# A change to a kernel

A Trainium2 kernel in Tile. Each change is traced through the code before it is run; then its result is given, and at the end why.

## The inputs

From the reference program:

~~~python
D_MODEL = 1024
BATCH = 1
SEQ = 256
DEPTH = 2
HEAD_DIM = 64
N_HEADS_A = D_MODEL // (2 * HEAD_DIM)
N_HEADS_B = D_MODEL // (2 * HEAD_DIM)
N_KV_B = N_HEADS_B // 4
N_HEADS_C = D_MODEL // HEAD_DIM
WINDOW_B = 128
DILATION_PAIRS = ((128, 1), (512, 4), (2048, 16))
BLOCK = 128
D_FF = 4 * D_MODEL
EPS = 1e-6
EVEN_IN_WIDTH = 3 * N_HEADS_A * HEAD_DIM + N_HEADS_B * HEAD_DIM + 2 * N_KV_B * HEAD_DIM
EVEN_MIX_WIDTH = (N_HEADS_A + N_HEADS_B) * HEAD_DIM
ODD_IN_WIDTH = 3 * N_HEADS_C * HEAD_DIM + N_HEADS_C
ODD_MIX_WIDTH = N_HEADS_C * HEAD_DIM
N_MIXERS = 2
N_ML_LAYERS = (DEPTH + 1) // 2
N_NSA_LAYERS = DEPTH // 2
RMS_EPS = 1e-6
LN_EPS = 1e-6
NEG_INF = -1e30
ML_INNER = 2 * D_MODEL
ML_HEADS = 4
ML_DH = ML_INNER // ML_HEADS
ML_CONV = 4
ML_QKV_BLK = 4
ML_NBLK = ML_INNER // ML_QKV_BLK
ML_CHUNK = 64
NSA_HEADS = 16
NSA_GROUPS = 4
NSA_HPG = NSA_HEADS // NSA_GROUPS
NSA_DK = 64
NSA_DV = 64
NSA_INNER = NSA_HEADS * NSA_DV
ROPE_DIM = NSA_DK // 4
CMP_BLOCK = 32
def setup_inputs(seed=0):
    out = dict(first_inputs(seed))
    for name, value in second_inputs(seed + 1).items():
        if name != "x":
            out[name + "_2"] = value
    return out
def setup_inputs(seed=0):
    import zlib
    import numpy as np
    out = dict(_drawn_inputs(seed))
    spreads = {}
    factors = {'g_mix': 3.781,
     'a_q_gain': 8.0,
     'a_k_gain': 8.0,
     'b_q_gain': 8.0,
     'b_k_gain': 8.0,
     'c_q_gain': 8.0,
     'c_k_gain': 8.0,
     'ml_norm_2': 3.593,
     'ml_conv_b_2': 3.734,
     'ml_ln_w_2': 8.0,
     'ml_skip_2': 8.0,
     'nsa_norm_2': 8.0,
     'nsa_b_gate_2': 29.739,
     'nsa_cmp_pe_2': 8.0,
     'final_norm_2': 25.84,
     'b_sinks': 38.913}
    for name, (base, spread) in spreads.items():
        noise = np.random.default_rng([zlib.crc32(name.encode()), seed]).standard_normal(out[name].shape)
        drawn = base * np.exp(spread * noise) if base else spread * noise
        out[name] = __import__('jax').numpy.asarray(drawn.astype(out[name].dtype))
    for name, factor in factors.items():
        out[name] = (out[name] * factor).astype(out[name].dtype)
    return out
~~~

## The kernel

This version passes the check below. Parts that the changes do not touch are left out, as marked.

~~~python
import numpy as np
import concourse.bass as bass
import concourse.tile as tile
from concourse import mybir
F32 = mybir.dt.float32
F32R = mybir.dt.float32r
I32 = mybir.dt.int32
AF = mybir.ActivationFunctionType
ALU = mybir.AluOpType
AX = mybir.AxisListType
P = 128
T = 256
KT = 8
EPS = 1e-6
BIG = 1e30
L0_A = 8
L0_IN = 9
L0_OUT = 4
L1_IN = 12
L1_OUT = 4
MLP_CH = 16
ML_IN = 16
ML_OUT = 8
class Cols:
    def __init__(self, **widths):
        self.at, n = {}, 0
        for k, w in widths.items():
            self.at[k] = (n, w)
            n += w
        self.n = n
    def __call__(self, t, k):
        o, w = self.at[k]
        return t[:, o:o + w]
    def fill(self, arrays):
        out = np.zeros((P, self.n), np.float32)
        for k, a in arrays.items():
            o, w = self.at[k]
            a = np.asarray(a, np.float32).reshape(a.shape[0], -1)
            assert a.shape[1] == w, (k, a.shape, w)
            out[:a.shape[0], o:o + w] = a
        return out
VEC = Cols(g=56, hg=6, sink=8, bf=1, cw=64, cb=16, lnw=16, skip=16, bif=8, bg=48, pe=32)
CST = Cols(ident=128, causal=256, mlmask=256, gmask=32, vmask=32, cc=32, ss=32, cmp=30, any=2,
           sel=16, cnt=1)
MLW = Cols(wq=64, wk=64, wv=64, wqr=256, wif=1536)
class Builder:
    def __init__(self, tc, aps):
        self.tc, self.nc, self.d = tc, tc.nc, aps
        self.chunk_no = 0
    def raw_chunk(self):
        w = self.ring.tile([P, 2048], F32, name="wraw", tag="wraw", bufs=3)
        self.nc.sync.dma_start(out=w, in_=self.d["w"][self.chunk_no])
        self.chunk_no += 1
        return w
    def chunk(self):
        nc = self.nc
        w = self.raw_chunk()
        hi = self.ring.tile([P, 2048], F32R, name="whi", tag="whi", bufs=3)
        lo = self.ring.tile([P, 2048], F32R, name="wlo", tag="wlo", bufs=3)
        for s in (slice(0, 1024), slice(1024, 2048)):
            nc.scalar.activation(hi[:, s], w[:, s], AF.Copy)
            nc.vector.tensor_tensor(lo[:, s], w[:, s], hi[:, s].bitcast(F32), op=ALU.subtract)
        return hi, lo
    def split(self, hi, lo, src):
        self.nc.scalar.activation(hi, src, AF.Copy)
        self.nc.vector.tensor_tensor(lo, src, hi.bitcast(F32), op=ALU.subtract)
    def gemm_tok(self, n=512):
        nc = self.nc
        ps = [self.pg.tile([P, 512], F32, name="g", tag="g") for _ in range(2)]
# ... lines 70 to 82 left out
    def gemm_small(self, hi, lo, n):
        nc = self.nc
        ps = self.pg.tile([P, 512], F32, name="g", tag="g")
# ... lines 86 to 96 left out
    def bank(self):
        return {"ps": self.pg.tile([P, 2, T], F32, name="g", tag="g"), "new": True}
    def bank_add(self, bank, w, blk, acts, last):
        nc = self.nc
        hi, lo = w
        for i, (ah, al) in enumerate(acts):
            for j in range(2):
                s = slice((blk + 2 * i + j) * P, (blk + 2 * i + j + 1) * P)
                o = bank["ps"][:, j]
                nc.tensor.matmul(o, hi[:, s], ah, start=bank["new"], stop=False)
                bank["new"] = False
                nc.tensor.matmul(o, hi[:, s], al, start=False, stop=False)
                nc.tensor.matmul(o, lo[:, s], ah, start=False, stop=last and j == 1 and i == len(acts) - 1)
    def gemm_feat(self):
        b = self.bank()
        self.bank_add(b, self.chunk(), 0, [(self.xh[:, k], self.xl[:, k]) for k in range(KT)], True)
        return b["ps"]
    def rsqrt(self, y, v):
        nc = self.nc
        n = v.shape[-1]
        t = self.small.tile([P, n], F32, name="rs_t", tag=f"rs_t{n}", bufs=2)
        nc.vector.tensor_scalar(t.bitcast(I32), v.bitcast(I32), 1, None, op0=ALU.logical_shift_right)
        nc.vector.tensor_scalar(y.bitcast(I32), t.bitcast(I32), -1.0, float(0x5F3759DF),
                                op0=ALU.mult, op1=ALU.add)
        for c in (3.0, 12.0, 768.0):
            nc.vector.tensor_tensor(t, y, y, op=ALU.mult)
            nc.vector.tensor_tensor(t, t, v, op=ALU.mult)
            nc.vector.scalar_tensor_tensor(y, t, c, y, op0=ALU.subtract, op1=ALU.mult)
        nc.vector.tensor_scalar(y, y, -1.0 / 8192.0, None, op0=ALU.mult)
    def norm_tile(self, kt, gi):
# ... lines 127 to 133 left out
        if kt == 0:
            self.acc = self.small.tile([P, T], F32, name="acc", tag="acc", bufs=1)
            nc.scalar.activation(self.acc, x, AF.Square)
        else:
            sq = self.small.tile([P, T], F32, name="sq", tag="sq", bufs=2)
            nc.scalar.activation(sq, x, AF.Square)
            nc.vector.tensor_tensor(self.acc, self.acc, sq, op=ALU.add)
    def norm_end(self, kind):
        nc = self.nc
        ps = self.pa.tile([P, 512], F32, name="a", tag="a")
        for b in range(2):
            nc.tensor.matmul(ps[:, b:b + 1], self.acc[:, b * P:(b + 1) * P], self.ones, start=True, stop=True)
        v = self.small.tile([P, 2], F32, name="nv", tag="nv", bufs=2)
        r = self.small.tile([P, 2], F32, name="nr", tag="nr", bufs=2)
        nc.vector.tensor_scalar(v, ps[:, :2], 1.0 / 1024.0, EPS, op0=ALU.mult, op1=ALU.add)
        if kind == "rsqrt":
            self.rsqrt(r, v)
        else:
            nc.vector.reciprocal(r, v)
        self.rstd = r
    def rstd_row(self, scale=1.0):
        nc = self.nc
        ps = self.pa.tile([P, 512], F32, name="a", tag="a")
        for b in range(2):
            nc.tensor.matmul(ps[:, b * P:(b + 1) * P], self.rstd[:, b:b + 1].to_broadcast([P, P]),
                             self.ident, start=True, stop=True)
        row = self.small.tile([P, T], F32, name="row", tag="row", bufs=2)
        nc.scalar.activation(row, ps[:, :T], AF.Copy, scale=scale)
        return row
    def residual(self, n0, ps, gi, row=None):
        nc = self.nc
        x = self.xT[:, n0:n0 + 2]
        if row is not None:
            t = self.small.tile([P, 2, T], F32, name="res", tag="res", bufs=1)
            nc.vector.tensor_tensor(t, ps, row.unsqueeze(1).to_broadcast([P, 2, T]), op=ALU.mult)
            ps = t
        nc.vector.tensor_tensor(x, ps, x, op=ALU.add)
        for kt in (n0, n0 + 1):
            self.norm_tile(kt, gi)
    def out_proj(self):
        banks = [self.bank() for _ in range(4)]
        def add(acts, last, gi=None):
            for q in range(2):
                w = self.chunk()
                for i in range(2):
                    n = 2 * q + i
                    self.bank_add(banks[n], w, 8 * i, acts, last)
                    if last:
                        self.residual(2 * n, banks[n]["ps"], gi)
        return add
    def mlp(self, gi_next):
        nc, tc = self.nc, self.tc
        with tc.tile_pool(name="mlp", bufs=2) as pool:
            hh = pool.tile([P, 32, T], F32R, name="hh", tag="hh", bufs=1)
            hl = pool.tile([P, 32, T], F32R, name="hl", tag="hl", bufs=1)
            for n in range(16):
                ps = self.gemm_feat()
                r = pool.tile([P, 2, T], F32, name="relu", tag="relu")
                s = pool.tile([P, 2, T], F32, name="rsq", tag="rsq")
# ... lines 193 to 203 left out
    def tok_evac(self, pool, ps, tag, sq=None, width=512, bufs=1):
        nc = self.nc
        t = pool.tile([P, 2, width], F32, name=tag, tag=tag, bufs=bufs)
        for b in range(2):
            nc.scalar.activation(t[:, b], ps[b], AF.Copy, scale=self.rstd[:, b:b + 1])
            if sq is not None:
                ss, nh = sq
                s = pool.tile([P, width], F32, name="hsq", tag="hsq", bufs=2)
                nc.scalar.activation(s[:, :nh * 64], ps[b][:, :nh * 64], AF.Square, scale=self.rstd[:, b:b + 1])
                nc.vector.tensor_reduce(ss[:, b], s[:, :nh * 64].rearrange("p (h d) -> p h d", d=64),
                                        axis=AX.X, op=ALU.add)
        return t
    def head_norm(self, pool, ss, tiles):
        nc = self.nc
        n = ss.shape[1] * ss.shape[2]
        v = pool.tile([P, n], F32, name="hv", tag=f"hv{n}", bufs=1)
        r = pool.tile([P, 2, n // 2], F32, name="hr", tag=f"hr{n}", bufs=1)
# ... lines 221 to 229 left out
    def to_feat(self, dst, t, c0, scale=None):
        nc = self.nc
        ps = self.pa.tile([P, 512], F32, name="a", tag="a")
        for b in range(2):
            nc.tensor.transpose(ps[:, b * P:(b + 1) * P], t[:, b, c0:c0 + P], self.ident)
        if scale is None:
            nc.scalar.activation(dst, ps[:, :T], AF.Copy)
        else:
            nc.scalar.activation(dst, ps[:, :T], AF.Copy, scale=scale)
    def softmax(self, pool, s, table, e0, e1, gate=None, nsink=None, sink=None):
        nc = self.nc
        L = pool.tile([P, 384], F32, name="L", tag="L", bufs=3)
        nm = pool.tile([P, 2], F32, name="nm", tag="nm", bufs=4)
        den = pool.tile([P, 2], F32, name="den", tag="den", bufs=4)
        blocks = ((0, slice(0, 128), slice(128, 256)), (1, slice(128, 384), slice(0, 256)))
        for b, c, tb in blocks:
            nc.vector.tensor_tensor_reduce(L[:, c], s[:, c], table[:, tb], op0=ALU.add, op1=ALU.min, scale=-1.0,
                                           scalar=BIG if nsink is None else nsink, accum_out=nm[:, b:b + 1])
        for b, c, tb in blocks:
            nc.scalar.activation(L[:, c], L[:, c], AF.Exp, bias=nm[:, b:b + 1], scale=-1.0,
                                 accum_out=den[:, b:b + 1])
        if sink is not None:
            es = pool.tile([P, 2], F32, name="es", tag="es", bufs=4)
            nc.scalar.activation(es, nm, AF.Exp, bias=sink, scale=1.0)
            nc.vector.tensor_tensor(den, den, es, op=ALU.add)
        inv = pool.tile([P, 2], F32, name="inv", tag="inv", bufs=4)
        nc.vector.reciprocal(inv, den)
        if gate is not None:
            nc.vector.tensor_tensor(inv, inv, gate, op=ALU.mult)
        for b, c, tb in blocks:
            nc.vector.tensor_scalar(L[:, c], L[:, c], inv[:, b:b + 1], None, op0=ALU.mult)
        return L
    def weights_T(self, pool, L):
        nc = self.nc
        ps = self.pa.tile([P, 512], F32, name="a", tag="a")
        for i in range(3):
            nc.tensor.transpose(ps[:, i * P:(i + 1) * P], L[:, i * P:(i + 1) * P], self.ident)
        pt = pool.tile([P, 384], F32, name="pt", tag="pt", bufs=3)
        nc.scalar.activation(pt, ps[:, :384], AF.Copy)
        return pt
    def scores(self, q, k, e0, extra=None):
        nc = self.nc
        s = self.pa.tile([P, 512], F32, name="a", tag="a")
        for c, t0, w in ((0, 0, P), (P, P, 2 * P)):
            nc.tensor.matmul(s[:, c:c + w], q[e0:e0 + 64, t0:t0 + P], k[e0:e0 + 64, :w],
                             start=True, stop=extra is None)
            if extra is not None:
                sel, rows = extra
                nc.tensor.matmul(s[:, c:c + w], sel, rows[:, :w], start=False, stop=True)
        return s
    def pv(self, o, e0, pt, v, c0, start, stop):
        nc = self.nc
        nc.tensor.matmul(o[e0:e0 + 64, :T], v[:, 0, c0:c0 + 64], pt[:, :T], start=start, stop=False)
        nc.tensor.matmul(o[e0:e0 + 64, P:T], v[:, 1, c0:c0 + 64], pt[:, T:], start=False, stop=stop)
    def causal_heads(self, pool, qT, kT, kidx, v, vcol, tables, yh, yl, npair, extra=None, sinks=None):
        for p in range(npair):
            o = self.pa.tile([P, 512], F32, name="a", tag="a")
            for e in range(2):
                h = 2 * p + e
                s = self.scores(qT[:, p], kT[:, kidx(p)], 64 * e, extra(h) if extra else None)
                kw = {}
                if sinks is not None:
                    kw = dict(nsink=sinks[0][:, h:h + 1], sink=sinks[1][:, h:h + 1])
                L = self.softmax(pool, s, tables(h), 0, 0, **kw)
                pt = self.weights_T(pool, L)
                self.pv(o, 64 * e, pt, v, vcol(p, e), True, True)
            self.split(yh[:, p], yl[:, p], o[:, :T])
    def layer0(self):
        nc, tc = self.nc, self.tc
        hg = VEC(self.vec, "hg")
        with tc.tile_pool(name="l0", bufs=2) as pool:
            tabs = pool.tile([P, 16, T], F32, name="tabs", tag="tabs", bufs=1)
            for i in range(2):
                nc.gpsimd.dma_start(out=tabs[:, 8 * i:8 * i + 8], in_=self.d["tabs"][:, 8 * i:8 * i + 8])
            gk = pool.tile([P, 2], F32, name="gk", tag="gk", bufs=1)
# ... lines 305 to 307 left out
            nsink = pool.tile([P, 8], F32, name="nsink", tag="nsink", bufs=1)
            sink = VEC(self.vec, "sink")
            nc.vector.tensor_scalar(nsink, sink, -1.0, None, op0=ALU.mult)
            qT = pool.tile([P, 8, T], F32, name="qT", tag="qT", bufs=1)
            kT = pool.tile([P, 5, T], F32, name="kT", tag="kT", bufs=1)
            yh = pool.tile([P, 8, T], F32R, name="yh", tag="yh", bufs=1)
            yl = pool.tile([P, 8, T], F32R, name="yl", tag="yl", bufs=1)
            ss = pool.tile([P, 2, 16], F32, name="ssA", tag="ssA", bufs=1)
            sb = pool.tile([P, 2, 10], F32, name="ssB", tag="ssB", bufs=1)
# ... lines 317 to 338 left out
    def layer1(self):
        nc, tc = self.nc, self.tc
        hg = VEC(self.vec, "hg")
        with tc.tile_pool(name="l1", bufs=2) as pool:
            wf = pool.tile([P, KT, 16], F32, name="wf", tag="wf", bufs=1)
            nc.gpsimd.dma_start(out=wf, in_=self.d["wf"])
            wfh = pool.tile([P, KT, 16], F32R, name="wfh", tag="wfh", bufs=1)
            wfl = pool.tile([P, KT, 16], F32R, name="wfl", tag="wfl", bufs=1)
            self.split(wfh, wfl, wf)
            gk = pool.tile([P, 1], F32, name="gk1", tag="gk1", bufs=1)
            nc.vector.scalar_tensor_tensor(gk, hg[:, 4:5], 0.125, hg[:, 5:6], op0=ALU.mult, op1=ALU.mult)
            qT = pool.tile([P, 8, T], F32, name="qT", tag="qT", bufs=1)
            kT = pool.tile([P, 8, T], F32, name="kT", tag="kT", bufs=1)
            yh = pool.tile([P, 8, T], F32R, name="yh", tag="yh", bufs=1)
            yl = pool.tile([P, 8, T], F32R, name="yl", tag="yl", bufs=1)
            negc = pool.tile([112, T], F32R, name="negc", tag="negc", bufs=1)
            nc.vector.memset(negc.bitcast(F32), 0.0)
            causal = CST(self.cst, "causal")
            def forget():
                ps = self.pa.tile([P, 512], F32, name="a", tag="a")
                o = ps[:16, :T]
                for kt in range(KT):
                    nc.tensor.matmul(o, wfh[:, kt], self.xh[:, kt], start=kt == 0, stop=False)
                    nc.tensor.matmul(o, wfh[:, kt], self.xl[:, kt], start=False, stop=False)
                    nc.tensor.matmul(o, wfl[:, kt], self.xh[:, kt], start=False, stop=kt == KT - 1)
                row = self.rstd_row()
                f = pool.tile([16, T], F32, name="f", tag="f", bufs=1)
                a = pool.tile([16, T], F32, name="fa", tag="fa", bufs=1)
                nc.vector.tensor_tensor(f, o, row[:16], op=ALU.mult)
                nc.vector.tensor_scalar(f, f, VEC(self.vec, "bf")[:16], None, op0=ALU.add)
                self.log_sigmoid(f, a)
                one = pool.tile([16, T], F32, name="fone", tag="fone", bufs=1)
                nc.vector.memset(one, 1.0)
                c = pool.tile([16, T], F32, name="fc", tag="fc", bufs=1)
                nc.vector.tensor_tensor_scan(c, one, f, 0.0, op0=ALU.mult, op1=ALU.add)
                for o in (0, 64):
                    nc.scalar.activation(negc[o:o + 16], c, AF.Copy, scale=-1.0)
                    nc.vector.scalar_tensor_tensor(negc[o + 32:o + 48], c, -1.0, negc[:16].bitcast(F32),
                                                   op0=ALU.mult, op1=ALU.subtract)
            def extra(h0):
                return lambda h: (self.selr[64 * (h % 2):64 * (h % 2) + 48, h0 + h:h0 + h + 1].to_broadcast([48, P]),
                                  negc[64 * (h % 2):64 * (h % 2) + 48])
            add = None
            for g in range(2):
                ss = pool.tile([P, 2, 16], F32, name="ss1", tag="ss1", bufs=2)
# ... lines 384 to 400 left out
    def log_sigmoid(self, f, a):
        nc = self.nc
        nc.vector.scalar_tensor_tensor(a, f, -1.0, f, op0=ALU.mult, op1=ALU.min)
        nc.scalar.activation(a, a, AF.Exp)
        nc.scalar.activation(a, a, AF.Ln, bias=1.0)
        nc.vector.scalar_tensor_tensor(f, f, 0.0, a, op0=ALU.min, op1=ALU.subtract)
    def mlstm(self):
        nc, tc = self.nc, self.tc
        vec, cst = self.vec, self.cst
        with tc.tile_pool(name="ml", bufs=2) as pool:
            G = pool.tile([P, 16, 4], F32, name="G", tag="G", bufs=1)
            W8 = pool.tile([P, 2, 16, 8], F32, name="W8", tag="W8", bufs=1)
            wv = pool.tile([P, 16, 4], F32, name="wv", tag="wv", bufs=1)
            cw = pool.tile([P, 64], F32, name="cw", tag="cw", bufs=1)
            cb = pool.tile([P, 16], F32, name="cb", tag="cb", bufs=1)
            with tc.tile_pool(name="mlw", bufs=1) as tmp:
                mlw = tmp.tile([P, MLW.n], F32, name="mlw", tag="mlw")
                nc.gpsimd.dma_start(out=mlw, in_=self.d["mlw"])
                t = tmp.tile([P, 512], F32, name="mlt", tag="mlt")
                w3 = tmp.tile([P, 16, 8], F32, name="mlw3", tag="mlw3")
# ... lines 421 to 439 left out
            xc = pool.tile([P, 16, T], F32, name="xc", tag="xc", bufs=1)
            v = pool.tile([P, 2, 2048], F32, name="mv", tag="mv", bufs=1)
            yk = pool.tile([P, 4, T], F32, name="yk", tag="yk", bufs=1)
            zs = pool.tile([P, 16, T], F32, name="zs", tag="zs", bufs=1)
            gps = self.pa.tile([P, 2, 8], F32, name="a", tag="a")
            row = None
            for n in range(8):
                ps = self.gemm_feat()
                if n == 0:
                    self.norm_end("rsqrt")
                    row = self.rstd_row()
                    row2 = self.small.tile([P, T], F32, name="row2", tag="row2", bufs=1)
                    nc.vector.tensor_scalar(row2, row, 0.5, None, op0=ALU.mult)
                xi = pool.tile([P, 2, T + 3], F32, name="xi", tag="xi", bufs=2)
                nc.vector.memset(xi[:, :, :3], 0.0)
                nc.vector.tensor_tensor(xi[:, :, 3:], ps, row.unsqueeze(1).to_broadcast([P, 2, T]), op=ALU.mult)
                vps = self.pa.tile([P, 2, T], F32, name="a", tag="a")
                for j in range(2):
                    f = 2 * n + j
                    c = pool.tile([P, T], F32, name="cv", tag="cv", bufs=2)
# ... lines 460 to 464 left out
                    u = pool.tile([P, T], F32, name="cu", tag="cu", bufs=2)
                    nc.scalar.activation(u, c, AF.Tanh)
                    nc.vector.scalar_tensor_tensor(xc[:, f], u, 1.0, c, op0=ALU.add, op1=ALU.mult)
                    bd = pool.tile([P, P], F32, name="bd", tag="bd", bufs=2)
# ... lines 469 to 471 left out
                    for b in range(2):
                        xb = xi[:, j, 3 + b * P:3 + (b + 1) * P]
                        nc.tensor.matmul(vps[:, b, j * P:(j + 1) * P], xb, bd, start=True, stop=True)
                        nc.tensor.matmul(gps[:, b], xc[:, f, b * P:(b + 1) * P], W8[:, 0, f],
                                         start=f == 0 and b == 0, stop=False)
                        nc.tensor.matmul(gps[:, b], xb, W8[:, 1, f], start=False, stop=f == 15 and b == 1)
                nc.scalar.activation(v[:, :, 2 * n * P:(2 * n + 2) * P], vps, AF.Copy)
            gt = pool.tile([P, 2, 8], F32, name="gt", tag="gt", bufs=1)
            nc.vector.tensor_tensor(gt, gps, VEC(vec, "bif").unsqueeze(1).to_broadcast([P, 2, 8]), op=ALU.add)
            ft = pool.tile([P, 2, 4], F32, name="ft", tag="ft", bufs=1)
            fa = pool.tile([P, 2, 4], F32, name="mfa", tag="mfa", bufs=1)
            nc.vector.tensor_copy(ft, gt[:, :, 4:])
            self.log_sigmoid(ft, fa)
            gp = self.pa.tile([P, 512], F32, name="a", tag="a")
            for b in range(2):
                nc.tensor.transpose(gp[:4, b * P:(b + 1) * P], gt[:, b, :4], self.ident)
                nc.tensor.transpose(gp[:4, T + b * P:T + (b + 1) * P], ft[:, b], self.ident)
            gr = pool.tile([4, 2, T], F32, name="gr", tag="gr", bufs=1)
            nc.scalar.activation(gr.rearrange("p a t -> p (a t)"), gp[:4], AF.Copy)
            one = pool.tile([4, T], F32, name="mone", tag="mone", bufs=1)
            nc.vector.memset(one, 1.0)
            bc = pool.tile([4, T], F32, name="mb", tag="mb", bufs=1)
            nc.vector.tensor_tensor_scan(bc, one, gr[:, 1], 0.0, op0=ALU.mult, op1=ALU.add)
            er = pool.tile([4, T], F32, name="me", tag="me", bufs=1)
            nc.vector.tensor_tensor(er, gr[:, 0], bc, op=ALU.subtract)
            mr = pool.tile([4, T], F32, name="mm", tag="mm", bufs=1)
            nc.vector.tensor_tensor_scan(mr, one, er, 0.0, op0=ALU.mult, op1=ALU.max)
            mrow = pool.tile([4, T], F32, name="mrow", tag="mrow", bufs=1)
            nc.vector.tensor_tensor(mrow, bc, mr, op=ALU.add)
            cp = self.pa.tile([P, 2, 2, 4], F32, name="a", tag="a")
            for b in range(2):
                nc.tensor.transpose(cp[:, 0, b], er[:, b * P:(b + 1) * P], self.ident[:4, :4])
                nc.tensor.transpose(cp[:, 1, b], mrow[:, b * P:(b + 1) * P], self.ident[:4, :4])
            ec = pool.tile([P, 2, 4], F32, name="ec", tag="ec", bufs=1)
            nc.vector.tensor_copy(ec, cp[:, 0])
            floor = pool.tile([P, 2, 4], F32, name="floor", tag="floor", bufs=1)
            nc.scalar.activation(floor, cp[:, 1], AF.Exp, scale=-1.0)
            mlm = CST(cst, "mlmask")
            ys = []
            for h in range(4):
                for n in range(2):
                    kps = self.pa.tile([P, 2, T], F32, name="a", tag="a")
                    for j in range(2):
                        f = 4 * h + 2 * n + j
                        bd = pool.tile([P, P], F32, name="bd", tag="bd", bufs=2)
                        nc.vector.tensor_tensor(bd.rearrange("p (m i) -> p m i", i=4),
                                                CST(cst, "gmask").unsqueeze(2).to_broadcast([P, 32, 4]),
                                                G[:, f].unsqueeze(1).to_broadcast([P, 32, 4]), op=ALU.mult)
                        nc.tensor.matmul(kps[:, j], bd, xc[:, f], start=True, stop=True)
                    nc.scalar.activation(yk[:, 2 * n:2 * n + 2], kps, AF.Copy)
                mp = self.pa.tile([P, 512], F32, name="a", tag="a")
                nc.tensor.matmul(mp[:, :T], self.ident[:4, h:h + 1].to_broadcast([4, P]), mr,
                                 start=True, stop=True)
                w = pool.tile([P, 384], F32, name="mw", tag="mw", bufs=2)
                nc.vector.scalar_tensor_tensor(w[:, :T], mp[:, :T], ec[:, 0, h:h + 1], mlm,
                                               op0=ALU.subtract, op1=ALU.max)
                nc.vector.scalar_tensor_tensor(w[:, T:], mp[:, P:T], ec[:, 1, h:h + 1], mlm[:, :P],
                                               op0=ALU.subtract, op1=ALU.max)
                nc.scalar.activation(w, w, AF.Exp, scale=-1.0)
                sp = self.pa.tile([P, 512], F32, name="a", tag="a")
                for k in range(4):
                    nc.tensor.matmul(sp[:, :T], yk[:, k, :P], xc[:, 4 * h + k], start=k == 0, stop=k == 3)
                for k in range(4):
                    nc.tensor.matmul(sp[:, T:384], yk[:, k, P:], xc[:, 4 * h + k, P:],
                                     start=k == 0, stop=k == 3)
                nc.vector.tensor_tensor(w, sp[:, :384], w, op=ALU.mult)
                hn = []
                for b in range(2):
                    np_ = self.pa.tile([P, 512], F32, name="a", tag="a")
                    dp = self.pa.tile([P, 512], F32, name="a", tag="a")
                    for s in range(b + 1):
                        pw = w[:, b * P:(b + 1) * P] if s == 0 else w[:, T:]
                        nc.tensor.matmul(np_, pw, v[:, s, h * 512:(h + 1) * 512], start=s == 0, stop=s == b)
                        nc.tensor.matmul(dp[:, :1], pw, self.ones, start=s == 0, stop=s == b)
                    st = pool.tile([P, 8], F32, name="lst", tag="lst", bufs=2)
                    bn = pool.tile([P, 6], F32, name="lbn", tag="lbn", bufs=2)
                    ag = pool.tile([P, 2], F32, name="lag", tag="lag", bufs=2)
# ... lines 549 to 558 left out
                    x = pool.tile([P, 512], F32, name="hn", tag="hn", bufs=2)
                    nc.vector.tensor_scalar(x, np_, ag[:, 0:1], st[:, 5:6], op0=ALU.subtract, op1=ALU.mult)
                    hn.append(x)
                for n in range(2):
                    tp = self.pa.tile([P, 2, T], F32, name="a", tag="a")
                    for j in range(2):
                        f = 4 * h + 2 * n + j
                        for b in range(2):
                            nc.tensor.transpose(tp[:, j, b * P:(b + 1) * P],
                                                hn[b][:, (2 * n + j) * P:(2 * n + j + 1) * P], self.ident)
                        nc.scalar.activation(xc[:, f], xc[:, f], AF.Copy, scale=VEC(vec, "skip")[:, f:f + 1])
                        nc.vector.scalar_tensor_tensor(xc[:, f], tp[:, j], VEC(vec, "lnw")[:, f:f + 1], xc[:, f],
                                                       op0=ALU.mult, op1=ALU.add)
            for n in range(8):
# ... lines 573 to 575 left out
                u = pool.tile([P, 2, T], F32, name="zu", tag="zu", bufs=1)
# ... lines 577 to 580 left out
            for h in range(4):
                yh = pool.tile([P, 4, T], F32R, name="yh", tag="yh", bufs=1)
                yl = pool.tile([P, 4, T], F32R, name="yl", tag="yl", bufs=1)
# ... lines 584 to 589 left out
    def nsa(self):
        nc, tc = self.nc, self.tc
        vec, cst = self.vec, self.cst
        with tc.tile_pool(name="nsa", bufs=2) as pool:
            wgr = pool.tile([P, KT * 48 + 256], F32, name="wgr", tag="wgr", bufs=1)
            nc.gpsimd.dma_start(out=wgr, in_=self.d["wg"])
            w2 = wgr[:, KT * 48:].rearrange("p (s c) -> p s c", s=2)
            wgh = pool.tile([P, KT, 48], F32R, name="wgh", tag="wgh", bufs=1)
            wgl = pool.tile([P, KT, 48], F32R, name="wgl", tag="wgl", bufs=1)
            self.split(wgh, wgl, wgr[:, :KT * 48].rearrange("p (k c) -> p k c", k=KT))
            E = pool.tile([P, 2, 4, P], F32, name="E", tag="E", bufs=1)
            Ev = E.rearrange("p s g (c k) -> p s g c k", k=8)
            row = None
            for s in range(2):
                ps = self.gemm_feat()
                if s == 0:
                    self.norm_end("rsqrt")
                    row = self.rstd_row()
                    row2 = self.small.tile([P, T], F32, name="row2", tag="row2", bufs=1)
# ... lines 609 to 617 left out
            kcT = pool.tile([P, 4, 15], F32, name="kcT", tag="kcT", bufs=1)
            vc = pool.tile([15, 4, 64], F32, name="vc", tag="vc", bufs=1)
            pe = VEC(vec, "pe").rearrange("p (s k) -> p s k", s=2)
            for s in range(2):
                w1 = self.raw_chunk()
                hp = self.pa.tile([P, 512], F32, name="a", tag="a")
                for k in range(16):
                    wk = w1[:, k * P:(k + 1) * P]
                    nc.tensor.matmul(hp[:, 0:60].rearrange("p (g c) -> p g c", g=4), wk,
                                     Ev[:, s, :, k // 8:k // 8 + 15, k % 8], start=k == 0, stop=False)
                    nc.tensor.matmul(hp[:, 60:61], wk, pe[:, s, k:k + 1], start=False, stop=k == 15)
                pb = pool.tile([P, 1], F32, name="pb", tag="pb", bufs=2)
                nc.vector.tensor_scalar(pb, hp[:, 60:61], 0.5, None, op0=ALU.mult)
                hc = pool.tile([P, 60], F32, name="hc", tag="hc", bufs=2)
                nc.vector.tensor_scalar(hc, hp[:, :60], 0.5, pb, op0=ALU.mult, op1=ALU.add)
                hu = pool.tile([P, 60], F32, name="hu", tag="hu", bufs=2)
                nc.scalar.activation(hu, hc, AF.Tanh)
                nc.vector.scalar_tensor_tensor(hc, hu, 1.0, hc, op0=ALU.add, op1=ALU.mult)
                op = self.pa.tile([P, 512], F32, name="a", tag="a")
# ... lines 637 to 644 left out
            q = pool.tile([P, 2, 1024], F32, name="nq", tag="nq", bufs=1)
            qr = pool.tile([P, 2, 1024], F32, name="nqr", tag="nqr", bufs=1)
            cc = CST(cst, "cc").rearrange("p (b c) -> p b c", b=2)
            sn = CST(cst, "ss").rearrange("p (b c) -> p b c", b=2)
            def rope(dst, src, nh, b):
                s3 = src.rearrange("p (h d) -> p h d", d=64)
                d3 = dst.rearrange("p (h d) -> p h d", d=64)
                a = pool.tile([P, 16, 16], F32, name="ra", tag="ra", bufs=1)
                t = pool.tile([P, 16, 16], F32, name="rt", tag="rt", bufs=1)
                nc.vector.tensor_tensor(a[:, :nh], s3[:, :, :16], cc[:, b].unsqueeze(1).to_broadcast([P, nh, 16]),
                                        op=ALU.mult)
                nc.vector.tensor_tensor(t[:, :nh, :8], s3[:, :, 8:16],
                                        sn[:, b, :8].unsqueeze(1).to_broadcast([P, nh, 8]), op=ALU.mult)
                nc.vector.tensor_tensor(t[:, :nh, 8:], s3[:, :, :8],
                                        sn[:, b, 8:].unsqueeze(1).to_broadcast([P, nh, 8]), op=ALU.mult)
                nc.vector.tensor_tensor(d3[:, :, :16], a[:, :nh], t[:, :nh], op=ALU.add)
# ... lines 661 to 668 left out
            for s in range(2):
# ... lines 670 to 672 left out
                kT = pool.tile([P, 2, T], F32, name="nkT", tag=f"nkT{s}", bufs=1)
# ... lines 674 to 678 left out
            gate = pool.tile([P, 2, 3, 16], F32, name="gate", tag="gate", bufs=1)
# ... lines 680 to 690 left out
            qT = pool.tile([P, 8, T], F32, name="nqT", tag="nqT", bufs=1)
            qrT = pool.tile([P, 8, T], F32, name="nqrT", tag="nqrT", bufs=1)
            zs = pool.tile([P, 8, T], F32, name="nzs", tag="nzs", bufs=1)
            yh = pool.tile([P, 8, T], F32R, name="yh", tag="yh", bufs=1)
            yl = pool.tile([P, 8, T], F32R, name="yl", tag="yl", bufs=1)
            causal = CST(cst, "causal")
            cmpm = CST(cst, "cmp").rearrange("p (b c) -> p b c", b=2)
            def zproj(n):
                ps = self.gemm_feat()
                z = zs[:, 2 * n:2 * n + 2]
                nc.vector.tensor_tensor(z, ps, row2.unsqueeze(1).to_broadcast([P, 2, T]), op=ALU.mult)
                u = pool.tile([P, 2, T], F32, name="zu", tag="zu", bufs=1)
                nc.scalar.activation(u, z, AF.Tanh)
                nc.vector.scalar_tensor_tensor(z.rearrange("p j t -> p (j t)"), u.rearrange("p j t -> p (j t)"), 1.0,
                                               z.rearrange("p j t -> p (j t)"), op0=ALU.add, op1=ALU.mult)
            def pair(p):
                self.to_feat(qrT[:, p], qr, p * P)
                self.to_feat(qT[:, p], q, p * P)
                o = self.pa.tile([P, 512], F32, name="a", tag="a")
                for e in range(2):
                    h, g, e0 = 2 * p + e, 2 * (p // 4) + e, 64 * e
                    for s in range(2):
                        sc = self.scores(qrT[:, p], kvT[s][:, p // 4], e0)
                        L = self.softmax(pool, sc, causal, 0, 0, gate=gate[:, :, 1 + s, h])
                        pt = self.weights_T(pool, L)
                        self.pv(o, e0, pt, kv[s], T + g * 64, s == 0, False)
                    sc = self.pa.tile([P, 2, 15], F32, name="a", tag="a")
                    for b in range(2):
                        nc.tensor.matmul(sc[:, b], qT[e0:e0 + 64, p, b * P:(b + 1) * P], kcT[e0:e0 + 64, g],
                                         start=True, stop=True)
                    L = pool.tile([P, 2, 15], F32, name="cL", tag="cL", bufs=2)
                    nm = pool.tile([P, 2], F32, name="nm", tag="nm", bufs=4)
                    den = pool.tile([P, 2], F32, name="den", tag="den", bufs=4)
                    for b in range(2):
                        nc.vector.tensor_tensor_reduce(L[:, b], sc[:, b], cmpm[:, b], op0=ALU.add, op1=ALU.min,
                                                       scale=-1.0, scalar=2 * BIG, accum_out=nm[:, b:b + 1])
                    for b in range(2):
                        nc.scalar.activation(L[:, b], L[:, b], AF.Exp, bias=nm[:, b:b + 1], scale=-1.0,
                                             accum_out=den[:, b:b + 1])
                    inv = pool.tile([P, 2], F32, name="inv", tag="inv", bufs=4)
                    nc.vector.reciprocal(inv, den)
                    nc.vector.tensor_tensor(inv, inv, gate[:, :, 0, h], op=ALU.mult)
                    nc.vector.tensor_tensor(L, L, inv.unsqueeze(2).to_broadcast([P, 2, 15]), op=ALU.mult)
                    tp = self.pa.tile([P, 512], F32, name="a", tag="a")
                    for b in range(2):
                        nc.tensor.transpose(tp[:15, b * P:(b + 1) * P], L[:, b], self.ident)
                    pt = pool.tile([15, T], F32, name="cpt", tag="cpt", bufs=2)
                    nc.scalar.activation(pt, tp[:15, :T], AF.Copy)
                    nc.tensor.matmul(o[e0:e0 + 64, :T], vc[:, g], pt, start=False, stop=True)
                y = pool.tile([P, T], F32, name="ny", tag="ny", bufs=2)
                nc.vector.tensor_tensor(y, o[:, :T], zs[:, p], op=ALU.mult)
                self.split(yh[:, p], yl[:, p], y)
# ... lines 743 to 749 left out
    def finish(self):
        nc = self.nc
        self.norm_end("rsqrt")
        row = self.rstd_row()
        with self.tc.tile_pool(name="fin", bufs=3) as pool:
            for n in range(4):
                o = pool.tile([P, 2, T], F32, name="fo", tag="fo")
                for j in range(2):
                    kt = 2 * n + j
                    g = VEC(self.vec, "g")[:, 48 + kt:49 + kt]
                    nc.vector.scalar_tensor_tensor(o[:, j], self.xT[:, kt], g, row, op0=ALU.mult, op1=ALU.mult)
                nc.sync.dma_start(out=self.d["out"][:, 2 * n:2 * n + 2], in_=o)
    def build(self, upto=99):
        nc, tc = self.nc, self.tc
        with tc.tile_pool(name="keep", bufs=1) as keep, \
                tc.tile_pool(name="ring", bufs=3) as self.ring, \
                tc.tile_pool(name="small", bufs=2) as self.small, \
                tc.tile_pool(name="pg", bufs=4, space=bass.MemoryType.PSUM) as self.pg, \
                tc.tile_pool(name="pa", bufs=4, space=bass.MemoryType.PSUM) as self.pa:
            self.vec = keep.tile([P, VEC.n], F32, name="vec", tag="vec")
            self.cst = keep.tile([P, CST.n], F32, name="cst", tag="cst")
            self.xT = keep.tile([P, KT, T], F32, name="xT", tag="xT")
            self.xh = keep.tile([P, KT, T], F32R, name="xh", tag="xh")
            self.xl = keep.tile([P, KT, T], F32R, name="xl", tag="xl")
            self.ones = keep.tile([P, 1], F32, name="ones", tag="ones")
            self.selr = keep.tile([112, 16], F32R, name="selr", tag="selr")
# ... lines 776 to 790 left out
def perm_heads(a, order, axis):
    s = list(a.shape)
    a = a.reshape(s[:axis] + [-1, 64] + s[axis + 1:])
    return np.take(a, order, axis=axis).reshape(s)
PERM_B = [0, 4, 1, 5, 2, 6, 3, 7]
PERM_N = [0, 4, 1, 5, 2, 6, 3, 7, 8, 12, 9, 13, 10, 14, 11, 15]
def pack_tok(w):
    n = w.shape[1]
    per = 2048 // n
    return w.reshape(-1, per, P, n).transpose(0, 2, 1, 3).reshape(-1, P, 2048)
def pack_feat(w, kgroup, npair_per_chunk):
    k, n = w.shape[0] // P, w.shape[1] // P
    a = w.reshape(k // kgroup, kgroup, P, n // (2 * npair_per_chunk), npair_per_chunk, 2, P)
    return a.transpose(0, 3, 2, 4, 1, 5, 6).reshape(k // kgroup, n // (2 * npair_per_chunk), P, 2048)
def pack_in(w):
    return pack_feat(w, 8, 1).reshape(-1, P, 2048)
def pack_out(w):
    return pack_feat(w, 4, 2).reshape(-1, P, 2048)
def pack_down(w):
    return pack_feat(w, 8, 1).transpose(1, 0, 2, 3).reshape(-1, P, 2048)
# ... lines 811 to 834 left out
    def feat(v):
        return v.reshape(-1, P).T
# ... lines 837 to 890 left out
def kernel(**inputs):
    import concourse.bacc as bacc
    from concourse.bass_utils import run_bass_kernel_spmd
    arrays = layout(inputs)
    nc = bacc.Bacc("TRN2", target_bir_lowering=False, num_devices=1)
    aps = {k: nc.dram_tensor(f"in_{k}", a.shape, F32, kind="ExternalInput").ap() for k, a in arrays.items()}
    aps["out"] = nc.dram_tensor("out_y", (P, KT, T), F32, kind="ExternalOutput").ap()
    with tile.TileContext(nc) as tc:
        Builder(tc, aps).build()
    r = run_bass_kernel_spmd(nc, [{f"in_{k}": a for k, a in arrays.items()}], core_ids=[0])
    y = np.asarray(r.results[0]["out_y"])
    return np.ascontiguousarray(y.transpose(2, 1, 0).reshape(1, T, 1024))
~~~

## The check

Each version is built for the chip and then run in the instruction-level simulator with its race detector on. The run must end, and the outputs must be finite and agree with the reference within bounds. A version can fail by a data race, a semaphore race, a deadlock, NaN or inf, wrong values, a read of memory that it has not written, or a refusal by the build. The simulator fills memory that was never written with NaN and refuses most reads of bytes that still belong to an earlier tile. Tile gives a tile its slot at its first write; tiles of one tag take their slots in the order in which the code first writes them, while other ready work may be reordered; a deadlock over slots is found when the kernel is built.

## Change 1, to the kernel above

~~~diff
--- before.py
+++ after.py
@@ -13,6 +13,7 @@
 KT = 8
 EPS = 1e-6
 BIG = 1e30
+PSUM = dict(s=2, t=2, o=1)
 L0_A = 8
 L0_IN = 9
 L0_OUT = 4
@@ -140,7 +141,7 @@
             nc.vector.tensor_tensor(self.acc, self.acc, sq, op=ALU.add)
     def norm_end(self, kind):
         nc = self.nc
-        ps = self.pa.tile([P, 512], F32, name="a", tag="a")
+        ps = self.pa.tile([P, 512], F32, name="t", tag="t", bufs=PSUM["t"])
         for b in range(2):
             nc.tensor.matmul(ps[:, b:b + 1], self.acc[:, b * P:(b + 1) * P], self.ones, start=True, stop=True)
         v = self.small.tile([P, 2], F32, name="nv", tag="nv", bufs=2)
@@ -153,7 +154,7 @@
         self.rstd = r
     def rstd_row(self, scale=1.0):
         nc = self.nc
-        ps = self.pa.tile([P, 512], F32, name="a", tag="a")
+        ps = self.pa.tile([P, 512], F32, name="t", tag="t", bufs=PSUM["t"])
         for b in range(2):
             nc.tensor.matmul(ps[:, b * P:(b + 1) * P], self.rstd[:, b:b + 1].to_broadcast([P, P]),
                              self.ident, start=True, stop=True)
@@ -229,7 +230,7 @@
             h0 += nh
     def to_feat(self, dst, t, c0, scale=None):
         nc = self.nc
-        ps = self.pa.tile([P, 512], F32, name="a", tag="a")
+        ps = self.pa.tile([P, 512], F32, name="t", tag="t", bufs=PSUM["t"])
         for b in range(2):
             nc.tensor.transpose(ps[:, b * P:(b + 1) * P], t[:, b, c0:c0 + P], self.ident)
         if scale is None:
@@ -261,7 +262,7 @@
         return L
     def weights_T(self, pool, L):
         nc = self.nc
-        ps = self.pa.tile([P, 512], F32, name="a", tag="a")
+        ps = self.pa.tile([P, 512], F32, name="t", tag="t", bufs=PSUM["t"])
         for i in range(3):
             nc.tensor.transpose(ps[:, i * P:(i + 1) * P], L[:, i * P:(i + 1) * P], self.ident)
         pt = pool.tile([P, 384], F32, name="pt", tag="pt", bufs=3)
@@ -269,7 +270,7 @@
         return pt
     def scores(self, q, k, e0, extra=None):
         nc = self.nc
-        s = self.pa.tile([P, 512], F32, name="a", tag="a")
+        s = self.pa.tile([P, 512], F32, name="s", tag="s", bufs=PSUM["s"])
         for c, t0, w in ((0, 0, P), (P, P, 2 * P)):
             nc.tensor.matmul(s[:, c:c + w], q[e0:e0 + 64, t0:t0 + P], k[e0:e0 + 64, :w],
                              start=True, stop=extra is None)
@@ -283,7 +284,7 @@
         nc.tensor.matmul(o[e0:e0 + 64, P:T], v[:, 1, c0:c0 + 64], pt[:, T:], start=False, stop=stop)
     def causal_heads(self, pool, qT, kT, kidx, v, vcol, tables, yh, yl, npair, extra=None, sinks=None):
         for p in range(npair):
-            o = self.pa.tile([P, 512], F32, name="a", tag="a")
+            o = self.pa.tile([P, 512], F32, name="o", tag="o", bufs=PSUM["o"])
             for e in range(2):
                 h = 2 * p + e
                 s = self.scores(qT[:, p], kT[:, kidx(p)], 64 * e, extra(h) if extra else None)
@@ -355,7 +356,7 @@
             nc.vector.memset(negc.bitcast(F32), 0.0)
             causal = CST(self.cst, "causal")
             def forget():
-                ps = self.pa.tile([P, 512], F32, name="a", tag="a")
+                ps = self.pa.tile([P, 512], F32, name="t", tag="t", bufs=PSUM["t"])
                 o = ps[:16, :T]
                 for kt in range(KT):
                     nc.tensor.matmul(o, wfh[:, kt], self.xh[:, kt], start=kt == 0, stop=False)
@@ -441,7 +442,7 @@
             v = pool.tile([P, 2, 2048], F32, name="mv", tag="mv", bufs=1)
             yk = pool.tile([P, 4, T], F32, name="yk", tag="yk", bufs=1)
             zs = pool.tile([P, 16, T], F32, name="zs", tag="zs", bufs=1)
-            gps = self.pa.tile([P, 2, 8], F32, name="a", tag="a")
+            gps = self.pa.tile([P, 2, 8], F32, name="o", tag="o", bufs=PSUM["o"])
             row = None
             for n in range(8):
                 ps = self.gemm_feat()
@@ -453,7 +454,7 @@
                 xi = pool.tile([P, 2, T + 3], F32, name="xi", tag="xi", bufs=2)
                 nc.vector.memset(xi[:, :, :3], 0.0)
                 nc.vector.tensor_tensor(xi[:, :, 3:], ps, row.unsqueeze(1).to_broadcast([P, 2, T]), op=ALU.mult)
-                vps = self.pa.tile([P, 2, T], F32, name="a", tag="a")
+                vps = self.pa.tile([P, 2, T], F32, name="s", tag="s", bufs=PSUM["s"])
                 for j in range(2):
                     f = 2 * n + j
                     c = pool.tile([P, T], F32, name="cv", tag="cv", bufs=2)
@@ -482,7 +483,7 @@
             fa = pool.tile([P, 2, 4], F32, name="mfa", tag="mfa", bufs=1)
             nc.vector.tensor_copy(ft, gt[:, :, 4:])
             self.log_sigmoid(ft, fa)
-            gp = self.pa.tile([P, 512], F32, name="a", tag="a")
+            gp = self.pa.tile([P, 512], F32, name="t", tag="t", bufs=PSUM["t"])
             for b in range(2):
                 nc.tensor.transpose(gp[:4, b * P:(b + 1) * P], gt[:, b, :4], self.ident)
                 nc.tensor.transpose(gp[:4, T + b * P:T + (b + 1) * P], ft[:, b], self.ident)
@@ -498,7 +499,7 @@
             nc.vector.tensor_tensor_scan(mr, one, er, 0.0, op0=ALU.mult, op1=ALU.max)
             mrow = pool.tile([4, T], F32, name="mrow", tag="mrow", bufs=1)
             nc.vector.tensor_tensor(mrow, bc, mr, op=ALU.add)
-            cp = self.pa.tile([P, 2, 2, 4], F32, name="a", tag="a")
+            cp = self.pa.tile([P, 2, 2, 4], F32, name="t", tag="t", bufs=PSUM["t"])
             for b in range(2):
                 nc.tensor.transpose(cp[:, 0, b], er[:, b * P:(b + 1) * P], self.ident[:4, :4])
                 nc.tensor.transpose(cp[:, 1, b], mrow[:, b * P:(b + 1) * P], self.ident[:4, :4])
@@ -510,7 +511,7 @@
             ys = []
             for h in range(4):
                 for n in range(2):
-                    kps = self.pa.tile([P, 2, T], F32, name="a", tag="a")
+                    kps = self.pa.tile([P, 2, T], F32, name="s", tag="s", bufs=PSUM["s"])
                     for j in range(2):
                         f = 4 * h + 2 * n + j
                         bd = pool.tile([P, P], F32, name="bd", tag="bd", bufs=2)
@@ -519,7 +520,7 @@
                                                 G[:, f].unsqueeze(1).to_broadcast([P, 32, 4]), op=ALU.mult)
                         nc.tensor.matmul(kps[:, j], bd, xc[:, f], start=True, stop=True)
                     nc.scalar.activation(yk[:, 2 * n:2 * n + 2], kps, AF.Copy)
-                mp = self.pa.tile([P, 512], F32, name="a", tag="a")
+                mp = self.pa.tile([P, 512], F32, name="s", tag="s", bufs=PSUM["s"])
                 nc.tensor.matmul(mp[:, :T], self.ident[:4, h:h + 1].to_broadcast([4, P]), mr,
                                  start=True, stop=True)
                 w = pool.tile([P, 384], F32, name="mw", tag="mw", bufs=2)
@@ -528,7 +529,7 @@
                 nc.vector.scalar_tensor_tensor(w[:, T:], mp[:, P:T], ec[:, 1, h:h + 1], mlm[:, :P],
                                                op0=ALU.subtract, op1=ALU.max)
                 nc.scalar.activation(w, w, AF.Exp, scale=-1.0)
-                sp = self.pa.tile([P, 512], F32, name="a", tag="a")
+                sp = self.pa.tile([P, 512], F32, name="s", tag="s", bufs=PSUM["s"])
                 for k in range(4):
                     nc.tensor.matmul(sp[:, :T], yk[:, k, :P], xc[:, 4 * h + k], start=k == 0, stop=k == 3)
                 for k in range(4):
@@ -537,8 +538,8 @@
                 nc.vector.tensor_tensor(w, sp[:, :384], w, op=ALU.mult)
                 hn = []
                 for b in range(2):
-                    np_ = self.pa.tile([P, 512], F32, name="a", tag="a")
-                    dp = self.pa.tile([P, 512], F32, name="a", tag="a")
+                    np_ = self.pa.tile([P, 512], F32, name="s", tag="s", bufs=PSUM["s"])
+                    dp = self.pa.tile([P, 512], F32, name="t", tag="t", bufs=PSUM["t"])
                     for s in range(b + 1):
                         pw = w[:, b * P:(b + 1) * P] if s == 0 else w[:, T:]
                         nc.tensor.matmul(np_, pw, v[:, s, h * 512:(h + 1) * 512], start=s == 0, stop=s == b)
@@ -560,7 +561,7 @@
                     nc.vector.tensor_scalar(x, np_, ag[:, 0:1], st[:, 5:6], op0=ALU.subtract, op1=ALU.mult)
                     hn.append(x)
                 for n in range(2):
-                    tp = self.pa.tile([P, 2, T], F32, name="a", tag="a")
+                    tp = self.pa.tile([P, 2, T], F32, name="t", tag="t", bufs=PSUM["t"])
                     for j in range(2):
                         f = 4 * h + 2 * n + j
                         for b in range(2):
@@ -620,7 +621,7 @@
             pe = VEC(vec, "pe").rearrange("p (s k) -> p s k", s=2)
             for s in range(2):
                 w1 = self.raw_chunk()
-                hp = self.pa.tile([P, 512], F32, name="a", tag="a")
+                hp = self.pa.tile([P, 512], F32, name="s", tag="s", bufs=PSUM["s"])
                 for k in range(16):
                     wk = w1[:, k * P:(k + 1) * P]
                     nc.tensor.matmul(hp[:, 0:60].rearrange("p (g c) -> p g c", g=4), wk,
@@ -633,7 +634,7 @@
                 hu = pool.tile([P, 60], F32, name="hu", tag="hu", bufs=2)
                 nc.scalar.activation(hu, hc, AF.Tanh)
                 nc.vector.scalar_tensor_tensor(hc, hu, 1.0, hc, op0=ALU.add, op1=ALU.mult)
-                op = self.pa.tile([P, 512], F32, name="a", tag="a")
+                op = self.pa.tile([P, 512], F32, name="t", tag="t", bufs=PSUM["t"])
                 if s == 0:
                     nc.tensor.matmul(op[:, :60], w2[:, 0], hc, start=True, stop=True)
                     nc.scalar.activation(kcT.rearrange("p g c -> p (g c)"), op[:, :60], AF.Copy, scale=0.125)
@@ -706,7 +707,7 @@
             def pair(p):
                 self.to_feat(qrT[:, p], qr, p * P)
                 self.to_feat(qT[:, p], q, p * P)
-                o = self.pa.tile([P, 512], F32, name="a", tag="a")
+                o = self.pa.tile([P, 512], F32, name="o", tag="o", bufs=PSUM["o"])
                 for e in range(2):
                     h, g, e0 = 2 * p + e, 2 * (p // 4) + e, 64 * e
                     for s in range(2):
@@ -714,7 +715,7 @@
                         L = self.softmax(pool, sc, causal, 0, 0, gate=gate[:, :, 1 + s, h])
                         pt = self.weights_T(pool, L)
                         self.pv(o, e0, pt, kv[s], T + g * 64, s == 0, False)
-                    sc = self.pa.tile([P, 2, 15], F32, name="a", tag="a")
+                    sc = self.pa.tile([P, 2, 15], F32, name="s", tag="s", bufs=PSUM["s"])
                     for b in range(2):
                         nc.tensor.matmul(sc[:, b], qT[e0:e0 + 64, p, b * P:(b + 1) * P], kcT[e0:e0 + 64, g],
                                          start=True, stop=True)
@@ -731,7 +732,7 @@
                     nc.vector.reciprocal(inv, den)
                     nc.vector.tensor_tensor(inv, inv, gate[:, :, 0, h], op=ALU.mult)
                     nc.vector.tensor_tensor(L, L, inv.unsqueeze(2).to_broadcast([P, 2, 15]), op=ALU.mult)
-                    tp = self.pa.tile([P, 512], F32, name="a", tag="a")
+                    tp = self.pa.tile([P, 512], F32, name="t", tag="t", bufs=PSUM["t"])
                     for b in range(2):
                         nc.tensor.transpose(tp[:15, b * P:(b + 1) * P], L[:, b], self.ident)
                     pt = pool.tile([15, T], F32, name="cpt", tag="cpt", bufs=2)
@@ -764,8 +765,8 @@
         with tc.tile_pool(name="keep", bufs=1) as keep, \
                 tc.tile_pool(name="ring", bufs=3) as self.ring, \
                 tc.tile_pool(name="small", bufs=2) as self.small, \
-                tc.tile_pool(name="pg", bufs=4, space=bass.MemoryType.PSUM) as self.pg, \
-                tc.tile_pool(name="pa", bufs=4, space=bass.MemoryType.PSUM) as self.pa:
+                tc.tile_pool(name="pg", bufs=3, space=bass.MemoryType.PSUM) as self.pg, \
+                tc.tile_pool(name="pa", bufs=1, space=bass.MemoryType.PSUM) as self.pa:
             self.vec = keep.tile([P, VEC.n], F32, name="vec", tag="vec")
             self.cst = keep.tile([P, CST.n], F32, name="cst", tag="cst")
             self.xT = keep.tile([P, KT, T], F32, name="xT", tag="xT")
~~~

### Trace

1. The hunks in order.
 - New constant `PSUM = dict(s=2, t=2, o=1)`.
 - `norm_end`, `rstd_row`, `to_feat`, `weights_T`, `forget`: PSUM tile moves from tag `a` to tag `t`, 2 slots.
 - `scores`: tag `s`, 2 slots. `causal_heads`: `o` gets tag `o`, 1 slot.
 - `mlstm`: `gps` to `o`; `vps`, `kps`, `mp`, `sp`, `np_` to `s`; `gp`, `cp`, `dp`, `tp` to `t`.
 - `nsa`: `hp` and `sc` to `s`; `op` and `tp` to `t`; the accumulator of `pair` to `o`.
 - `build`: pool `pg` goes from `bufs=4` to `bufs=3`; the default of `pa` goes from 4 to 1. Shapes and indices stay.

2. Space. Each PSUM tile is at most `[P, 512]` F32, or 2 KiB per partition, one bank. Tags: `g` 3, `s` 2, `t` 2, `o` 1, total 8. The Trainium skill's PSUM page gives 8 banks of 2 KiB per partition. The sum fits exactly, provided that no other PSUM tag lives in the lines left out.

3. Does `o` with one slot block `causal_heads`? Pair 0: `scores` writes an `s` tile, `weights_T` a `t` tile, then `pv` makes the first write of `o`. The second head does the same, and `self.split(yh[:, p], yl[:, p], o[:, :T])` reads it last. Pair 1's `pv` waits for that split, which needs nothing from pair 1. Middle and last pairs repeat this. It closes, at a cost in overlap only.

4. Does `pair` in `nsa` hold `o` across something that needs it? Each head takes two `scores` tiles, two `weights_T` tiles, one `sc` and one `tp`. `s` tiles are freed by `tensor_tensor_reduce`, `t` tiles by `activation(pt, ...)`. None of those readers needs a later tile of its own tag. `o` is freed by `nc.vector.tensor_tensor(y, o[:, :T], zs[:, p], op=ALU.mult)`. It closes on that line.

5. Does `gps` hold `o` too long in `mlstm`? It is first written at n=0 and last at n=7 (`stop=f == 15 and b == 1`), then read into `gt`. Inside the loop `vps` takes `s`, `norm_end` and `rstd_row` take `t`, `gemm_feat` takes `g`. No other `o` tile is written before `gt`. It closes.

6. Can `t` jam in `forget`? `ps` holds one slot until `nc.vector.tensor_tensor(f, o, row[:16], op=ALU.mult)`. `rstd_row` needs the second, freed by its own activation. Two slots, two live tiles; an earlier `t` tile drains through its own reader. In the b loop of `mlstm`, `np_` is in `s` and `dp` in `t`, one each per b, so b=1 fits beside b=0. The heads' `kps`, `mp`, `sp` are each read before a third is needed. It closes on those readers.

7. Does `pg` with three slots suffice? `gemm_tok` opens `for _ in range(2)`, two slots. `gemm_feat` opens one. `out_proj` is different: `banks = [self.bank() for _ in range(4)]`, all of tag `g`. The `tile()` calls take no slot; the first matmul into each does.

8. Hand run of `add(acts, last)`. With q=0 it writes banks[0] and banks[1] from one chunk; with q=1 it writes banks[2] and banks[3] from the next. The reader, `self.residual(2 * n, banks[n]["ps"], gi)`, runs only under `if last:`. A group that is not last therefore leaves all four banks unread and unreleased. With three slots, banks 0, 1, 2 take them, and the first matmul into banks[3] waits for one of the earlier three to be released.

9. Is there more than one call per `add`? `pack_out` uses `pack_feat(w, 4, 2)`: four k-tiles per group and two output pairs per chunk, so two chunks cover eight output tiles for one k-group. `L0_OUT = 4` and `L1_OUT = 4` are two groups; `ML_OUT = 8` is four groups. The calling lines are left out, but these counts match two chunks per call: two calls, and four calls in `mlstm`. The non-last case is thus the ordinary one.

10. Could the order of work rescue it? Other ready work may be reordered, so with two groups (layer 0) the second group's matmuls into banks[0] might go ahead of banks[3]. The ring allows it: the first chunk is finished by banks 0 and 1, the second is still held for banks[3], and three slots leave room for the third chunk. With `yh` of `[P, 8, T]` the second group's activations also have space. So step 8 alone does not prove a permanent stop in layer 0; whether the scheduler takes that route is not settled by the printed lines.

11. The same question for `mlstm`. The loop is `for h in range(4):` with `yh = pool.tile([P, 4, T], F32R, name="yh", tag="yh", bufs=1)` and the same for `yl`. Group h=0 supplies its activations to all four banks. banks[3] in that group needs yh(0), so yh(0) stays held until the first matmuls of banks[3] have run. yh(1) needs the single `yh` slot, so it waits for yh(0). Group h=3, the last, needs yh(3), which waits in turn for yh(2) and yh(1).

12. The cycle: banks[3]'s first write waits for a `g` slot; a `g` slot comes back only when `residual` reads banks[0], banks[1] or banks[2] after group h=3; group h=3 needs yh(3); yh(3) needs yh(0) released; yh(0) is released only after the matmuls of banks[3] in group h=0. Reordering cannot cut this, since every edge is a slot or a data dependency. Before the change the fourth `g` slot broke it. One reservation: lines 584 to 589, where `add` is called, are left out; the per-h tile of four k-tiles and `ML_OUT = 8` fit only that use.

13. Remaining places. `zproj` and the MLP use one `g` bank at a time and are unaffected by a third slot instead of a fourth. The start flags keep working: each renamed tile still owns a whole bank, and the bits cleared by `start=True` stay within it, as the PSUM page of the Trainium skill describes for the zero region. `gps` relies on a single start at f=0, b=0, unchanged. No numerical or unwritten-read fault appears.

14. Weighing. The tag split itself closes everywhere traced, and eight banks fit. The fault is `bufs=3` against the four accumulators that `out_proj` keeps open across groups. In layer 0 it is possible; in the mLSTM output projection it holds on every order. A slot deadlock is found when the kernel is built, ahead of any value. The forecast is a deadlock.

Verdict before the run: it deadlocks (chance of passing: 4 in 100).

### Result

The version deadlocked.

~~~text
DeadlockException: Deadlock detected!
Tile yh_8456 (needed by I-8459, InstActivation from kernel.py::66) is waiting for a slot of tag 'yh' (without tag= or offset=, a tile's tag is its name) of pool 'ml' (bufs=1); all of that tag's slots are held by yh_8336.
Tile whi_8586 (needed by I-8588, InstActivation from kernel.py::62) is waiting for a slot of tag 'whi' (without tag= or offset=, a tile's tag is its name) of pool 'ring' (bufs=3); all of that tag's slots are held by whi_8402, whi_8466, whi_8522.
Tile g_8335 (needed by I-8432, InstMatmult from kernel.py::107) is waiting for a slot of tag 'g' (without tag= or offset=, a tile's tag is its name) of pool 'pg' (bufs=3); all of that tag's slots are held by g_8332, g_8333, g_8334.
Tile wraw_8781 (needed by I-8782, InstDMACopy from kernel.py::53) is waiting for a slot of tag 'wraw' (without tag= or offset=, a tile's tag is its name) of pool 'ring' (bufs=3); all of that tag's slots are held by wraw_8584, wraw_8640, wraw_8704.
If the tiles on a line above must be live at the same time, raise bufs= for their tag or give some of them another tag.
  line 899, in kernel: with tile.TileContext(nc) as tc:
~~~

## Trying a fix

Step 12 found this cycle: `g_8335`, the fourth accumulator, lacks a slot because `g_8332`, `g_8333` and `g_8334` hold all three, while `yh_8456` waits for `yh_8336`. Tag `g` needs four banks, so one must leave the other tags; `s` has one live tile at a time.

~~~diff
--- before.py
+++ after.py
@@ -14,5 +14,5 @@
 EPS = 1e-6
 BIG = 1e30
-PSUM = dict(s=2, t=2, o=1)
+PSUM = dict(s=1, t=2, o=1)
 L0_A = 8
 L0_IN = 9
@@ -766,5 +766,5 @@
                 tc.tile_pool(name="ring", bufs=3) as self.ring, \
                 tc.tile_pool(name="small", bufs=2) as self.small, \
-                tc.tile_pool(name="pg", bufs=3, space=bass.MemoryType.PSUM) as self.pg, \
+                tc.tile_pool(name="pg", bufs=4, space=bass.MemoryType.PSUM) as self.pg, \
                 tc.tile_pool(name="pa", bufs=1, space=bass.MemoryType.PSUM) as self.pa:
             self.vec = keep.tile([P, VEC.n], F32, name="vec", tag="vec")
~~~

Four `g` slots let all four output banks stay open, and 4 + 1 + 2 + 1 is still eight banks. Each printed `s` tile has its last reader before the next `s` tile is written, so one slot closes. Tag `t` keeps two because `forget` holds one across `rstd_row`. The remaining risk is a left-out line that needs two `s` tiles, or a later fault hidden so far; both look small. Chance of passing: 92 in 100.

The patched version passed the check.

The pass confirms that four `g`, one `s`, two `t` and one `o` slots fit and that the waits close, which also settles the forecast's doubt about left-out lines; the patched version was not run on a chip. The patch cures the fault and keeps the tag split and `o`'s single slot. It gives up the smaller `pg` and the second `s` slot, so the next `scores` tile waits for `softmax` to read the last one.

## Why change 1 failed

A tile keeps its slot until its last use has run. When the code holds more tiles of a tag open at once than the tag has slots, the build deadlocks unless the uses that free a slot can be moved ahead of the next tile's first write. The rule comes from the message and the code. Before the change `pg` had `bufs=4`, one slot for each accumulator of `out_proj`, and that protected these lines.

On a chip. The build stops while the instructions are being ordered, so no program exists and nothing reaches a chip.

The trace in hindsight. Step 8 decided it, and steps 11 and 12 made the cycle certain in `mlstm`, given the calls they assumed. The bank count in step 2 holds.

Steps 9, 11 and 12 rested on the calling lines left out, which steps 9 and 12 said; the stop agrees with their reading. Step 10's doubt about layer 0 is settled only so far: the `yh` tiles reported are of pool `ml`, and the other tiles' numbers lie close to theirs, so the message points at no layer 0 tile.

To carry over. When a pool's `bufs` is lowered or its tiles are moved to other tags, count the tiles of each tag held open at once, such as the four banks of `out_proj` read only in the last group, and compare that with the new slot count. Where the count is higher, ask whether the work that frees a slot can run before the next tile's first write.
